# A change to a kernel

A Trainium2 kernel in raw Bass for eight cores. Each change is traced through the code before it is run; then its result is given, and at the end why.

## The inputs

From the reference program:

~~~python
D_MODEL = 1024
BATCH = 8
SEQ = 2048
DEPTH = 2
DEC_BATCH = 128
DEC_SEQ = 4
PAST_LEN = 16384
PAGE_SIZE = 128
EXPAND = 2
D_MIX = EXPAND * D_MODEL
D_A = D_MIX // 2
D_B = D_MIX - D_A
N_HEADS_A = 8
HEAD_DIM_A = D_A // N_HEADS_A
N_HEADS_B = 8
CONV_A_W = 31
CONV_B_W = 3
D_IN = 3 * D_A + 4 * D_B
RMS_EPS = 1e-6
LN_EPS = 1e-5
kernel_name = "hybrid_conformer_shortconv_decode_step"
def setup_inputs(seed: int = 0) -> dict:
    key = jax.random.key(seed)
    ks = jax.random.split(key, 14)
    f32 = jnp.float32
    x_prompt = jax.random.normal(ks[0], (BATCH, SEQ, D_MODEL), f32)
    x_sample = jax.random.normal(ks[1], (DEC_BATCH, DEC_SEQ, D_MODEL), f32)
    state_conv_a = 0.5 * jax.random.normal(ks[2], (DEPTH, DEC_BATCH, CONV_A_W - 1, D_A), f32)
    state_conv_b = 0.5 * jax.random.normal(ks[3], (DEPTH, DEC_BATCH, CONV_B_W - 1, D_B), f32)
    norm_g = 1.0 + 0.02 * jax.random.normal(ks[4], (DEPTH, D_MODEL), f32)
    w_in = jax.random.normal(ks[5], (DEPTH, D_MODEL, D_IN), f32) * D_MODEL ** -0.5
    conv_a_w = jax.random.normal(ks[6], (DEPTH, CONV_A_W, D_A), f32) * CONV_A_W ** -0.5
    conv_a_b = 0.01 * jax.random.normal(ks[7], (DEPTH, D_A), f32)
    ln_a_g = 1.0 + 0.02 * jax.random.normal(ks[8], (DEPTH, D_A), f32)
    ln_a_b = 0.01 * jax.random.normal(ks[9], (DEPTH, D_A), f32)
    conv_b_w = jax.random.normal(ks[10], (DEPTH, CONV_B_W, D_B), f32) * CONV_B_W ** -0.5
    w_out = jax.random.normal(ks[11], (DEPTH, D_MIX, D_MODEL), f32) * D_MIX ** -0.5
    final_g = 1.0 + 0.02 * jax.random.normal(ks[12], (D_MODEL,), f32)
    return {"x_prompt": x_prompt, "x_sample": x_sample,
            "state_conv_a": state_conv_a, "state_conv_b": state_conv_b,
            "norm_g": norm_g, "w_in": w_in, "conv_a_w": conv_a_w, "conv_a_b": conv_a_b,
            "ln_a_g": ln_a_g, "ln_a_b": ln_a_b, "conv_b_w": conv_b_w, "w_out": w_out,
            "final_g": final_g}
~~~

## The kernel

This version passes the check below. Parts that the changes do not touch are left out, as marked.

~~~python
from contextlib import ExitStack
import numpy as np
import concourse.bass as bass
import concourse.mybir as mybir
from concourse.bass_utils import run_bass_kernel_spmd
F32 = mybir.dt.float32
BF16 = mybir.dt.bfloat16
AF = mybir.ActivationFunctionType
ALU = mybir.AluOpType
N_CORES = 8
D = 1024
DEPTH = 2
SEQ = 2048
NS = 16
DS = 4
NSD = NS * DS
T = SEQ + NSD
KC = 8
WA = 31
WB = 3
RMS_EPS = 1e-6
LN_EPS = 1e-5
BLOCKS = [(0, 424), (424, 424), (848, 424), (1272, 424), (1696, 416)]
NB = len(BLOCKS)
BW = 424
NPL = SEQ - BLOCKS[-1][0]
NW = 10
HP = 16
HQ = NPL // 2
QN = SEQ // 2
UQ = HP + QN
UHN = (WA - 1) * NS
USW = NS * (WA - 1 + DS)
NM = 4
NT = 8
RW = BW + 4 * (NM - 1)
NR = 2
NSQ = 4
VHN = (WB - 1) * NS
VSW = NS * (WB - 1 + DS)
A, B = "A", "B"
class Rot:
    def __init__(self, ids):
        self.ids = list(ids)
        self.i = 0
    def next(self):
        v = self.ids[self.i % len(self.ids)]
        self.i += 1
        return v
def weight_order():
    order, at = [], {}
# ... lines 52 to 66 left out
W_ORDER, W_AT = weight_order()
# ... lines 68 to 80 left out
W_USER = weight_user()
def plan():
    out = []
    th, tt, d2, ac, rr, banks = Rot(range(2)), Rot(range(2)), Rot(range(2)), Rot(range(2)), Rot(range(3)), Rot(range(8))
    w = {"loaded": 0, "dead": 0}
    def add(what, *key, at=None):
        out.append((what, key, at))
    def wload(n, gate=None):
        for _ in range(n):
            if w["loaded"] < len(W_ORDER) and w["loaded"] < w["dead"] + NW:
                add("wload", w["loaded"], at=gate)
                w["loaded"] += 1
    def wneed(i):
        wload(i - w["loaded"])
    def squares(n, b):
        for kp in range(4):
            add("sq", n, b, kp)
    def sums(n, b, bank):
        for kp in range(4):
            add("ss", n, b, kp, at=bank)
    def root(n, b):
        add("rr", n, b, at=rr.next())
    def stats(n, b, bank):
        squares(n, b)
        sums(n, b, bank)
        root(n, b)
    def apply(n, b, ks=range(KC)):
        for k in ks:
            add("ha", n, b, k)
    def final(b, ks, split=False):
        for k in ks:
            if split:
                add("fscale", b, k)
                add("fmul", b, k)
            else:
                add("fin", b, k)
            if k % 2:
                add("ystore", b, k // 2)
    def norm(n, b, ks):
        if n < DEPTH:
            apply(n, b, ks)
        else:
            final(b, ks)
    def conv(h, p, bk):
        for half in range(2):
            add("conv", h, p, half, at=bk[half])
        for half in range(2):
            add("cast", h, p, half, at=bk[half])
    bd = {}
    def mean(h, b, bank):
        add("mean", h, b, at=bank)
        add("d2", h, b, at=(bank, d2.next()))
        bd[h, b] = bank
    def var(h, b, bank):
        add("var", h, b, at=bank)
    def rstd(h, b, bank):
        add("rstd", h, b, at=(bank, 2 if b == NB - 1 else b % 2))
    tt_of = {}
    def norm_tt(h, b):
        tt_of[h, b] = tt.next()
        add("tt", h, b, at=(bd[h, b], tt_of[h, b]))
    def silu(h, b):
        add("silu", h, b, at=tt_of[h, b])
    def y(h, b):
        add("y", h, b, at=tt_of[h, b])
    th_of = {}
    def tanh(h, b, bank):
        th_of[h, b] = th.next()
        add("tanh", h, b, at=(bank, th_of[h, b]))
    def glu(h, b, bank):
        add("u", h, b, at=(bank, th_of[h, b]))
        add("copy", h, b)
# ... lines 153 to 217 left out
    def late_single(b, prev2):
        if b == 0 and prev2 is not None:
            norm_tt(prev2, 4)
            silu(prev2, 4)
    def out_block(o, b, next_bank, hook=None):
        for m in range(KC):
            bk = next_bank()
            add("out", o, b, m, at=bk)
            add("add", o, b, m, at=bk)
            if hook is not None:
                hook(m)
    def samples(h):
        j = h % 8
        w["dead"] += 3
        if j == 7:
            wload(1)
        add("samp", h, 0)
        wload(1 if j == 7 else 2)
        add("samp", h, 1)
        if j < 7:
            add("hista", h + 1)
# ... lines 239 to 242 left out
        def gate(b):
            add("gate", 0, b, at=bk[b][0])
        def value_z(b):
            add("val", 0, b, at=bk[b][1])
            add("z", 0, b, at=bk[b][2])
        def evac(b):
            tanh(0, b, bk[b][0])
            glu(0, b, bk[b][1])
            add("sz", 0, b, at=bk[b][2])
# ... lines 252 to 280 left out
        wload(1, gate=("u", 0, 3))
# ... lines 282 to 299 left out
    def a_step(h, b, cur, prev, prev2):
        l, j = divmod(h, 8)
        sg, sv, sz = step_banks[b]
        def extra(at):
            if h == 1 and b == 0:
                if at == 0:
                    norm_tt(0, 0)
                    norm_tt(0, 1)
                elif at == 1:
                    silu(0, 0)
                    silu(0, 1)
                elif at == 2:
                    y(0, 0)
                    y(0, 1)
            if h == 8:
                if b < 3 and at == 2:
                    apply(1, b + 2)
                if b == 0 and at == 1:
                    squares(1, 4)
                elif b == 0 and at == 3:
                    sums(1, 4, 6)
                    root(1, 4)
        pipe(0, b, cur, prev, prev2)
        extra(0)
        add("gate", h, b, at=sg)
        tanh(h, b, sg)
        pipe(1, b, cur, prev, prev2)
        late_single(b, prev2)
        extra(1)
        add("val", h, b, at=sv)
        glu(h, b, sv)
        pipe(2, b, cur, prev, prev2)
# ... lines 332 to 340 left out
    pend = []
    def taps(h, b, acc):
        add("taps", h, b, at=acc)
    def flush():
        while pend:
            h, b = pend.pop(0)
            acc = ac.next()
            taps(h, b, acc)
            add("yb", h, b, at=acc)
    def b_step(h, b, first, mid=None):
        l, j = divmod(h, 8)
        last = b == NB - 1
        prev = 8 * l + 7
        if first:
            bz, bg, bc, bh = ((2, 3, 0, 1), (0, 1, 2, 3), (0, 1, 2, 3), (2, 3, 0, 1), (0, 1, 2, 3))[b]
            pipe(0, b, None, prev, prev - 1)
        else:
            bz, bg = banks.next(), banks.next()
        add("bz", h, b, at=bz)
        if b == 2:
            add("bhist", h)
        if first:
            pipe(1, b, None, prev, prev - 1)
        add("szb", h, b, at=bz)
        if first:
            late_single(b, prev - 1)
        add("bg", h, b, at=bg)
        add("gbz", h, b, at=bg)
        if first:
            pipe(2, b, None, prev, prev - 1)
        if pend and pend[0][1] % 2:
            flush()
        if not first:
            bc = banks.next()
        slot = th.next()
        add("bc", h, b, at=bc)
        add("cg", h, b, at=(bc, slot))
        if mid is not None:
            mid()
        if not first:
            bh = banks.next()
        add("bh", h, b, at=bh)
        if first:
            pipe(3, b, None, prev, prev - 1)
        add("v", h, b, at=(bh, slot))
        if not first:
            flush()
        pend.append((h, b))
        if last and not first:
            flush()
    add("consts")
    wload(1)
    wload(2, gate=("x", 0, 3))
    add("um")
    wload(2)
    b0_rot = ((2, 3, 6, 7, 0, 1), (0, 1, 4, 5, 6, 7, 2, 3), (0, 1, 4, 5, 2, 3), (2, 3, 4, 5, 0, 1), (0, 1, 4, 5, 6, 7, 2, 3))
    out_rot = ((0, 2, 3, 1), (1, 0, 2, 1, 0, 2, 3, 2), (3, 1, 0, 2), (0, 3, 2, 1), (2, 3, 1, 2, 3, 1, 0, 3))
    for l in range(DEPTH):
        for j in range(8):
            h = 8 * l + j
# ... lines 401 to 421 left out
        for j in range(8):
            h = 8 * l + j
            o = {0: 1, 3: 2, 7: 3}.get(j)
            wneed(W_AT[B, l, j] + (8 if o else 4))
            if j == 6 and l + 1 < DEPTH:
                add("prep", 8)
            if l == 0 and j == 1:
                add("cw_a", 1)
            if l == 0 and j in (1, 4):
                add("oacopy", j // 4)
            n = l + 1
            end = n == DEPTH
            def out_norm(b):
                if j == 7 and b == 1:
                    stats(n, 0, banks.next())
                def hook(m):
                    if j != 7 or b == 0:
                        return
                    if b == 1 and m >= 4:
                        norm(n, 0, [2 * m - 8, 2 * m - 7])
                    elif b in (2, 3) and m == 1:
                        stats(n, b - 1, banks.next())
                        if end:
                            final(b - 1, range(4), True)
                    elif b == 4 and m == 0:
                        squares(n, 3)
                        if end:
                            final(2, range(4, KC), True)
                    elif b == 4 and m == 4:
                        sums(n, 3, banks.next())
                        root(n, 3)
                        if end:
                            final(3, range(4), True)
                out_block(4 * l + o, b, banks.next, hook)
                if j == 7 and b == 3 and end:
                    final(1, range(4, KC))
                elif j == 7 and b == 4:
                    norm(n, 3 if end else 1, range(4 if end else 0, KC))
            for b in range(NB):
                if j == 0:
                    b_step(h, b, True)
                    if b == NB - 1:
                        w["dead"] += 4
                    wload(4)
                    out_block(4 * l + o, b, Rot(b0_rot[b]).next)
                    if b == 1:
                        add("astore", l)
                    if b % 2:
                        hp, bp = pend.pop(0)
                        acc = ac.next()
                        taps(hp, bp, acc)
                        add("yb", hp, bp, at=acc)
                    elif b == NB - 1:
                        flush()
                else:
                    b_step(h, b, False, (lambda: out_norm(b - 2)) if o and b >= 2 else None)
                    if b == NB - 1:
                        w["dead"] += 4
                    wload(4)
            if j == 7:
                add("bstore", l)
            if o and j:
                out_norm(NB - 2)
                out_norm(NB - 1)
            if o:
                w["dead"] += 4
    stats(DEPTH, NB - 1, banks.next())
    final(NB - 1, range(KC))
    return out
PLAN = plan()
SIGNALS = {"taps": lambda h, b: 7 if b == NB - 1 else 3, "rr": lambda n, b: 2, "rstd": lambda h, b: 2,
           "samp": lambda h, half: 6,
           "u": lambda h, b: 4 if b == NB - 1 else 1, "v": lambda h, b: 4 if b == NB - 1 else 1}
def counts():
    table, total = {}, {}
    for what, key, _ in PLAN:
        total[what] = total.get(what, 0) + SIGNALS.get(what, lambda *k: 1)(*key)
        table[(what, *key)] = total[what]
    return table
COUNT = counts()
RR_SLOT = {key: at for what, key, at in PLAN if what == "rr"}
RR_BANK = {(key[0], key[1]): at for what, key, at in PLAN if what == "ss"}
D2_SLOT = {key: at[1] for what, key, at in PLAN if what == "d2"}
class Once:
    def __init__(self, engine):
        self.engine = engine
        self.seen = {}
    def wait_ge(self, sem, value):
        if self.seen.get(sem.num, 0) < value:
            self.engine.wait_ge(sem, value)
            self.seen[sem.num] = value
def build_nc():
    nc = bass.Bass("TRN2", target_bir_lowering=False)
    es = ExitStack()
    def din(name, shape, dt=F32):
        return nc.dram_tensor(name, list(shape), dt, kind="ExternalInput").ap()
    def dout(name, shape, dt=F32):
        return nc.dram_tensor(name, list(shape), dt, kind="ExternalOutput").ap()
# ... lines 520 to 536 left out
    def sb(name, shape, dt):
        return es.enter_context(nc.sbuf_tensor(name, list(shape), dt))
    x_sb = sb("x_sb", [128, KC, T], F32)
    h_sb = sb("h_sb", [128, KC, T], BF16)
# ... lines 541 to 548 left out
    sq = sb("sq", [128, NSQ, 2, BW], BF16)
# ... lines 550 to 553 left out
    rstd_t = sb("rstd_t", [128, 3, BW], F32)
    tt_t = sb("tt_t", [128, 2, BW], F32)
    acc = sb("acc", [128, 2, BW], F32)
# ... lines 557 to 566 left out
    vecs = sb("vecs_sb", [128, 72], F32)
# ... lines 568 to 570 left out
    psum = es.enter_context(nc.psum_tensor("ps", [128, 8, 512], F32))
    stage_sem = {what: es.enter_context(nc.semaphore("s_" + what)) for what in dict.fromkeys(s[0] for s in PLAN)}
    def dma_sem(name):
        return es.enter_context(nc.semaphore("d_" + name))
# ... lines 575 to 578 left out
    vecs_in, cmat_in, cwa_in, cwb_in, histb_in, um_in = [dma_sem(n) for n in ("vecs", "cmat", "cwa", "cwb", "histb", "um")]
    y_out = [dma_sem(f"y{q}") for q in range(4)]
    a_out, b_out, copy_out = dma_sem("a_out"), dma_sem("b_out"), dma_sem("copy_out")
    def done(what, *key, less=0):
        return stage_sem[what], COUNT[(what, *key)] - less
    def weight(i):
        return w_in[i % NW], 16 * (i // NW + 1)
    def copied(h, p):
        n = 3 * h + p
        return rep_in[n % NR], 128 * (n // NR + 1)
    def bank(i, n):
        return psum[:, i, 0:n]
    def sz_slot(h, b):
        return b if b < NB - 1 else NB - 1 + h % 2
    def cols(b):
        return BLOCKS[b]
    def bias_of(h):
        return cbias[:, h:h + 1]
    def finals(b):
        return [(f, b, k) for k in range(KC) for f in ("fin", "fmul") if (f, b, k) in COUNT]
    def tensor(e):
        pe = Once(e)
        emptied = {}
        def claim(bk):
            if bk in emptied:
                pe.wait_ge(*done(*emptied[bk]))
        def project(i, l, b, bk, what):
            c0, n = cols(b)
            slot = i % NW
            pe.wait_ge(*weight(i))
            claim(bk)
            for k in range(KC):
                pe.wait_ge(*done("ha", l, b, k))
                mm = e.matmul(bank(bk, n), lhsT=wsl[:, slot, k * 128:(k + 1) * 128], rhs=h_sb[:, k, c0:c0 + n],
                              start=(k == 0), stop=(k == KC - 1))
            mm.then_inc(stage_sem[what], 1)
        for what, key, at in PLAN:
            if what == "ss":
                n, b, kp = key
                nb = cols(b)[1]
                pe.wait_ge(*done("consts"))
                if kp == 0:
                    claim(at)
                pe.wait_ge(*done("sq", n, b, kp))
                for i in range(2):
                    mm = e.matmul(bank(at, nb), lhsT=ones_s[:], rhs=sq[:, kp, i, 0:nb],
# ... lines 625 to 627 left out
            elif what == "bias":
                claim(at)
                pe.wait_ge(cmat_in, 16)
                pe.wait_ge(vecs_in, 16)
                e.matmul(psum[:, at, 0:16], lhsT=cmat[:, 0:128], rhs=vecs[:, 16:32], start=True, stop=True).then_inc(stage_sem["bias"], 1)
                emptied[at] = ("cbias",)
            elif what in ("gate", "val", "z"):
# ... lines 635 to 657 left out
            elif what == "mean":
# ... lines 659 to 669 left out
                if single:
                    pe.wait_ge(*done("cmat16"))
                    pe.wait_ge(*done("samp", h, 1))
                    mm = e.matmul(psum[:, at, NPL:cols(b)[1]], lhsT=cmat16[:], rhs=cbs[:], start=False, stop=True, skip_group_check=True)
                mm.then_inc(stage_sem["mean"], 1)
                emptied[at] = ("tt", h, b)
            elif what == "var":
                h, b = key
                nb = cols(b)[1]
                claim(at)
                pe.wait_ge(*done("d2", h, b))
                e.matmul(bank(at, nb), lhsT=ones_v[:], rhs=d2[:, D2_SLOT[h, b], 0:nb], start=True, stop=True).then_inc(stage_sem["var"], 1)
                emptied[at] = ("rstd", h, b)
            elif what == "out":
# ... lines 684 to 688 left out
                for kk in range(4):
                    pe.wait_ge(*weight(i0 + kk))
                    pe.wait_ge(*done("y" if part < 2 else "yb", 8 * l + 4 * (part % 2) + kk, b))
                for kk in range(4):
                    mm = e.matmul(bank(at, n), lhsT=wsl[:, (i0 + kk) % NW, m * 128:(m + 1) * 128], rhs=y_sb[:, kk, c0:c0 + n],
                                  start=(kk == 0), stop=(kk == 3))
                mm.then_inc(stage_sem["out"], 1)
                emptied[at] = ("add", o, b, m)
    def scalar(e):
        act = Once(e)
        root_free, th_free, sz_free, d2_free = {}, {}, {}, {}
        for what, key, at in PLAN:
            if what == "consts":
                e.dma_start(out=vecs[:], in_=vecs_d).then_inc(vecs_in, 16)
                e.dma_start(out=cmat[:], in_=cmat_d).then_inc(cmat_in, 16)
            elif what == "cw_a":
                l, = key
                if l:
                    act.wait_ge(*done("prep", 8 * l - 1))
                e.dma_start(out=cw_a[:], in_=cw_a_d[:, l]).then_inc(cwa_in, 16)
            elif what == "cw_b":
# ... lines 710 to 715 left out
            elif what == "cbias":
                act.wait_ge(*done("bias"))
                e.activation(out=cbias[:], in_=psum[:, at, 0:16], func=AF.Copy).then_inc(stage_sem["cbias"], 1)
            elif what == "sq":
                n, b, kp = key
                c0, nb = cols(b)
                if n == 0:
                    act.wait_ge(x_in[b][kp], 16)
                else:
                    act.wait_ge(*done("add", 4 * n - 1, b, 2 * kp))
                    act.wait_ge(*done("add", 4 * n - 1, b, 2 * kp + 1))
                if b:
                    act.wait_ge(*done("ss", n, b - 1, kp))
                elif n:
                    act.wait_ge(*done("samp", 8 * n - 1, 1))
                e.activation(out=sq[:, kp, :, 0:nb], in_=x_sb[:, 2 * kp:2 * kp + 2, c0:c0 + nb], func=AF.Square).then_inc(stage_sem["sq"], 1)
            elif what == "rr":
                n, b = key
                nb = cols(b)[1]
                act.wait_ge(*done("ss", n, b, 3))
                for reader in root_free.get(at, ()):
                    act.wait_ge(*done(*reader))
                e.activation(out=rstd_t[:, at, 0:nb], in_=bank(RR_BANK[n, b], nb), func=AF.Ln, bias=RMS_EPS).then_inc(stage_sem["rr"], 1)
                act.wait_ge(*done("rr", n, b, less=1))
                e.activation(out=rstd_t[:, at, 0:nb], in_=rstd_t[:, at, 0:nb], func=AF.Exp, scale=-0.5).then_inc(stage_sem["rr"], 1)
                root_free[at] = [("ha", n, b, KC - 1)] if n < DEPTH else finals(b)
            elif what == "tanh":
                h, b = key
                bk, slot = at
                n = cols(b)[1]
                act.wait_ge(*done("gate", h, b))
                if slot in th_free:
                    act.wait_ge(*done(*th_free[slot]))
                e.activation(out=th_t[:, slot, 0:n], in_=bank(bk, n), func=AF.Tanh, scale=0.5).then_inc(stage_sem["tanh"], 1)
                th_free[slot] = ("u", h, b)
            elif what == "cg":
                h, b = key
                bk, slot = at
                n = cols(b)[1]
                act.wait_ge(*done("bc", h, b))
                act.wait_ge(*done(*th_free[slot]))
                e.activation(out=th_t[:, slot, 0:n], in_=bank(bk, n), func=AF.Copy).then_inc(stage_sem["cg"], 1)
                th_free[slot] = ("v", h, b)
            elif what in ("sz", "szb"):
                h, b = key
                n = cols(b)[1]
                slot = sz_slot(h, b)
                act.wait_ge(*done("z" if what == "sz" else "bz", h, b))
                if slot in sz_free:
                    act.wait_ge(*done(*sz_free[slot]))
                e.activation(out=sz_t[:, slot, 0:n], in_=bank(at, n), func=AF.Silu).then_inc(stage_sem[what], 1)
                sz_free[slot] = ("y" if what == "sz" else "yb", h, b)
            elif what == "d2":
                h, b = key
                bk, slot = at
                n = cols(b)[1]
                act.wait_ge(*done("mean", h, b))
                act.wait_ge(*done("cbias"))
                if slot in d2_free:
                    act.wait_ge(*done(*d2_free[slot]))
                e.activation(out=d2[:, slot, 0:n], in_=bank(bk, n), func=AF.Square, bias=bias_of(h)).then_inc(stage_sem["d2"], 1)
                d2_free[slot] = ("var", h, b)
            elif what == "rstd":
                h, b = key
                bk, slot = at
                n = cols(b)[1]
                act.wait_ge(*done("var", h, b))
                for reader in root_free.get(slot, ()):
                    act.wait_ge(*done(*reader))
                e.activation(out=rstd_t[:, slot, 0:n], in_=bank(bk, n), func=AF.Ln, bias=LN_EPS).then_inc(stage_sem["rstd"], 1)
                act.wait_ge(*done("rstd", h, b, less=1))
                e.activation(out=rstd_t[:, slot, 0:n], in_=rstd_t[:, slot, 0:n], func=AF.Exp, scale=-0.5).then_inc(stage_sem["rstd"], 1)
                root_free[slot] = [("tt", h, b)]
            elif what == "silu":
                h, b = key
                n = cols(b)[1]
                act.wait_ge(vecs_in, 16)
                act.wait_ge(*done("tt", h, b))
                e.activation(out=tt_t[:, at, 0:n], in_=tt_t[:, at, 0:n], func=AF.Silu,
                             scale=vecs[:, 32 + h:33 + h], bias=vecs[:, 48 + h:49 + h]).then_inc(stage_sem["silu"], 1)
            elif what == "fscale":
                b, k = key
                c0, n = cols(b)
                act.wait_ge(*done("sq", DEPTH, b, 3))
                e.activation(out=x_sb[:, k, c0:c0 + n], in_=x_sb[:, k, c0:c0 + n], func=AF.Copy,
                             scale=vecs[:, 64 + k:65 + k]).then_inc(stage_sem["fscale"], 1)
    def vector(e):
        dve = Once(e)
        tt_free, acc_free = {}, {}
        for what, key, at in PLAN:
# ... lines 806 to 812 left out
            elif what == "ha":
                n, b, k = key
                c0, nb = cols(b)
                dve.wait_ge(vecs_in, 16)
                dve.wait_ge(*done("rr", n, b))
                if n == 0:
                    dve.wait_ge(x_in[b][k // 2], 16)
# ... lines 820 to 822 left out
                e.scalar_tensor_tensor(out=h_sb[:, k, c0:c0 + nb], in0=x_sb[:, k, c0:c0 + nb], scalar=vecs[:, 8 * n + k:8 * n + k + 1],
                                       in1=rstd_t[:, slot, 0:nb], op0=ALU.mult, op1=ALU.mult).then_inc(stage_sem["ha"], 1)
            elif what == "fin":
                b, k = key
# ... lines 827 to 831 left out
                                       in1=rstd_t[:, slot, 0:n], op0=ALU.mult, op1=ALU.mult).then_inc(stage_sem["fin"], 1)
# ... lines 833 to 850 left out
            elif what == "u":
# ... lines 852 to 866 left out
                e.scalar_tensor_tensor(out=ubuf[:, :, q0:q0 + HQ], in0=th_t[:, slot, 0:NPL].rearrange("r (p q) -> r p q", p=2), scalar=1.0,
                                       in1=bank(bk, NPL).rearrange("r (p q) -> r p q", p=2),
                                       op0=ALU.add, op1=ALU.mult).then_inc(stage_sem["u"], 1)
                if h:
                    dve.wait_ge(*done("samp", h - 1, 1))
                e.scalar_tensor_tensor(out=usam[:, UHN:USW], in0=th_t[:, slot, NPL:n], scalar=1.0, in1=psum[:, bk, NPL:n],
                                       op0=ALU.add, op1=ALU.mult).then_inc(stage_sem["u"], 1)
                if l:
                    dve.wait_ge(b_out, 32 * l)
                e.scalar_tensor_tensor(out=oa_t[:, j, 0:hw], in0=th_t[:, slot, HQ - hw:HQ], scalar=1.0, in1=psum[:, bk, HQ - hw:HQ],
                                       op0=ALU.add, op1=ALU.mult).then_inc(stage_sem["u"], 1)
                e.scalar_tensor_tensor(out=oa_t[:, j, hw:], in0=th_t[:, slot, NPL - hw:n], scalar=1.0, in1=psum[:, bk, NPL - hw:n],
                                       op0=ALU.add, op1=ALU.mult).then_inc(stage_sem["u"], 1)
            elif what == "cast":
                h, p, half = key
# ... lines 882 to 887 left out
                e.tensor_copy(cb[:, half, 0:n], bank(at, n)).then_inc(stage_sem["cast"], 1)
            elif what == "tt":
                h, b = key
                bk, slot = at
                n = cols(b)[1]
                dve.wait_ge(*done("cbias"))
                dve.wait_ge(*done("rstd", h, b))
                if slot in tt_free:
                    dve.wait_ge(*done(*tt_free[slot]))
                rs = 2 if b == NB - 1 else b % 2
                e.scalar_tensor_tensor(out=tt_t[:, slot, 0:n], in0=bank(bk, n), scalar=bias_of(h), in1=rstd_t[:, rs, 0:n],
                                       op0=ALU.add, op1=ALU.mult).then_inc(stage_sem["tt"], 1)
                tt_free[slot] = ("y", h, b)
            elif what == "y":
                h, b = key
                l, j = divmod(h, 8)
                c0, n = cols(b)
                dve.wait_ge(*done("silu", h, b))
                dve.wait_ge(*done("sz", h, b))
                o = 4 * l + j // 4
                if o:
                    dve.wait_ge(*done("out", o - 1, b, KC - 1))
                e.tensor_tensor(out=y_sb[:, j % 4, c0:c0 + n], in0=tt_t[:, at, 0:n], in1=sz_t[:, sz_slot(h, b), 0:n],
                                op=ALU.mult).then_inc(stage_sem["y"], 1)
            elif what == "add":
                o, b, m = key
                c0, n = cols(b)
                dve.wait_ge(*done("out", o, b, m))
                e.tensor_tensor(out=x_sb[:, m, c0:c0 + n], in0=x_sb[:, m, c0:c0 + n], in1=bank(at, n), op=ALU.add).then_inc(stage_sem["add"], 1)
            elif what == "astore":
                l, = key
# ... lines 919 to 933 left out
            elif what == "v":
# ... lines 935 to 944 left out
                if b < NB - 1:
                    e.tensor_tensor(out=ubuf[:, b % 2, q0:q0 + n], in0=bank(bk, n), in1=th_t[:, slot, 0:n], op=ALU.mult).then_inc(stage_sem["v"], 1)
                    continue
                e.tensor_tensor(out=ubuf[:, :, q0:q0 + HQ], in0=bank(bk, NPL).rearrange("r (p q) -> r p q", p=2),
                                in1=th_t[:, slot, 0:NPL].rearrange("r (p q) -> r p q", p=2), op=ALU.mult).then_inc(stage_sem["v"], 1)
                e.tensor_tensor(out=vsam[:, VHN:], in0=psum[:, bk, NPL:n], in1=th_t[:, slot, NPL:n], op=ALU.mult).then_inc(stage_sem["v"], 1)
                dve.wait_ge(a_out, 32 * (l + 1))
                e.tensor_tensor(out=ob_t[:, j, 0:1], in0=psum[:, bk, HQ - 1:HQ], in1=th_t[:, slot, HQ - 1:HQ], op=ALU.mult).then_inc(stage_sem["v"], 1)
                e.tensor_tensor(out=ob_t[:, j, 1:], in0=psum[:, bk, NPL - 1:n], in1=th_t[:, slot, NPL - 1:n], op=ALU.mult).then_inc(stage_sem["v"], 1)
            elif what == "taps":
                h, b = key
# ... lines 956 to 959 left out
                def tap(out, v, k, step):
                    wcol = cw_b[:, l, j, k:k + 1]
                    if k == 0:
                        ins = e.tensor_scalar_mul(out=out, in0=v, scalar1=wcol)
                    else:
                        dve.wait_ge(*done("taps", h, b, less=SIGNALS["taps"](h, b) - step))
                        ins = e.scalar_tensor_tensor(out=out, in0=v, scalar=wcol, in1=out, op0=ALU.mult, op1=ALU.add)
                    ins.then_inc(stage_sem["taps"], 1)
                dve.wait_ge(cwb_in, 16)
                if at in acc_free:
                    dve.wait_ge(*done(*acc_free[at]))
                acc_free[at] = ("yb", h, b)
                dve.wait_ge(*done("v", h, b, less=3 if b == NB - 1 else 0))
                if b == NB - 1:
                    a3 = ac[:, 0:NPL].rearrange("r (p q) -> r p q", p=2)
                    tap(a3, ubuf[:, :, q0 - 1:q0 - 1 + HQ], 0, 0)
                    tap(a3, ubuf[:, :, q0:q0 + HQ], 2, 1)
                    tap(ac[:, 0:HQ], ubuf[:, 1, q0 - 1:q0 - 1 + HQ], 1, 2)
                    tap(ac[:, HQ:NPL], ubuf[:, 0, q0:q0 + HQ], 1, 3)
# ... lines 979 to 990 left out
            elif what == "yb":
# ... lines 992 to 995 left out
                dve.wait_ge(*done("gbz", h, b))
                dve.wait_ge(*done("out", 4 * l + 1 + j // 4, b, KC - 1))
                e.tensor_tensor(out=y_sb[:, j % 4, c0:c0 + n], in0=acc[:, at, 0:n], in1=sz_t[:, sz_slot(h, b), 0:n],
                                op=ALU.mult).then_inc(stage_sem["yb"], 1)
    def gpsimd(e):
        pool = Once(e)
        for what, key, at in PLAN:
# ... lines 1003 to 1015 left out
            elif what == "samp":
# ... lines 1017 to 1019 left out
                if half == 0:
                    pool.wait_ge(hista_in[h % 2], 16 * (h // 2 + 1))
                    pool.wait_ge(*done("hist", h))
                    pool.wait_ge(*done("u", h, NB - 1, less=2))
                    if h % 8 == 0:
                        pool.wait_ge(*done("ss", h // 8, NB - 1, 3))
                if half or h:
                    pool.wait_ge(*done("samp", h - 1 + half, 1 - half))
                e.tensor_tensor(
                    out=prod[:, :, :], in0=bass.AP(u.tensor, u.offset, [list(u.ap[0]), [NS, WA], [1, 32]]),
                    in1=hista[:, h % 2, UHN:UHN + WA].unsqueeze(2).broadcast_to([128, WA, 32]), op=ALU.mult).then_inc(stage_sem["samp"], 1)
                n = WA
                step = 1
                while n > 2:
                    m = (n + 1) // 2
                    pool.wait_ge(*done("samp", h, half, less=6 - step))
                    e.tensor_tensor(out=prod[:, 0:n - m, :], in0=prod[:, 0:n - m, :], in1=prod[:, m:n, :], op=ALU.add).then_inc(stage_sem["samp"], 1)
                    n = m
                    step += 1
                pool.wait_ge(*done("samp", h, half, less=1))
                if h and half == 0:
                    pool.wait_ge(*done("mean", h - 1, NB - 1))
                e.tensor_tensor(out=cbs[:, t0:t0 + 32], in0=prod[:, 0, :], in1=prod[:, 1, :], op=ALU.add).then_inc(stage_sem["samp"], 1)
            elif what == "fmul":
                b, k = key
                c0, n = cols(b)
                pool.wait_ge(*done("fscale", b, k))
                pool.wait_ge(*done("rr", DEPTH, b))
                slot = RR_SLOT[DEPTH, b]
                e.tensor_tensor(out=x_sb[:, k, c0:c0 + n], in0=x_sb[:, k, c0:c0 + n], in1=rstd_t[:, slot, 0:n], op=ALU.mult).then_inc(stage_sem["fmul"], 1)
    def sync(e):
        sp = Once(e)
        for b, (c0, n) in enumerate(BLOCKS):
            for q in range(4):
                e.dma_start(out=x_sb[:, 2 * q:2 * q + 2, c0:c0 + n], in_=xT[:, 2 * q:2 * q + 2, c0:c0 + n]).then_inc(x_in[b][q], 16)
        for what, key, at in PLAN:
            if what == "copy":
# ... lines 1057 to 1060 left out
                slot = (3 * h + p) % NR
                sp.wait_ge(*done("u", h, b, less=3 if last else 0))
                if b % 2 == 0 and 3 * h + p >= NR:
                    hp, pp = divmod(3 * h + p - NR, 3)
                    sp.wait_ge(*done("conv", hp, pp, 1))
                for i in ((0, 1) if last else (b % 2,)):
                    for sh in range(4):
# ... lines 1068 to 1070 left out
            elif what == "hista":
                h, = key
                if h > 1:
                    sp.wait_ge(*done("samp", h - 2, 1))
                e.dma_start(out=hista[:, h % 2, :], in_=hist_a_d[:, h // 8, h % 8]).then_inc(hista_in[h % 2], 16)
            elif what == "astore":
                l, = key
                sp.wait_ge(*done("astore", l))
                e.dma_start(out=oa_p[:, l], in_=oa_t[:, :, 0:WA - 1]).then_inc(a_out, 16)
                e.dma_start(out=oa_new[:, l], in_=oa_t[:, :, WA - 1:]).then_inc(a_out, 16)
            elif what == "bstore":
                l, = key
                sp.wait_ge(*done("v", 8 * l + 7, NB - 1))
                e.dma_start(out=ob_p[:, l], in_=ob_t[:, :, 0:WB - 1]).then_inc(b_out, 16)
                e.dma_start(out=ob_new[:, l], in_=ob_t[:, :, WB - 1:]).then_inc(b_out, 16)
            elif what == "ystore":
                b, q = key
                c0, n = cols(b)
                for k in (2 * q, 2 * q + 1):
                    sp.wait_ge(*done("fmul" if ("fmul", b, k) in COUNT else "fin", b, k))
                e.dma_start(out=y_fm[:, 2 * q:2 * q + 2, c0:c0 + n], in_=x_sb[:, 2 * q:2 * q + 2, c0:c0 + n]).then_inc(y_out[q], 16)
        for q in range(4):
            sp.wait_ge(y_out[q], 16 * NB)
        sp.wait_ge(a_out, 32 * DEPTH)
        sp.wait_ge(b_out, 32 * DEPTH)
        sp.wait_ge(copy_out, 16 * DEPTH)
    block = es.enter_context(nc.Block())
    block.tensor(tensor)
    block.scalar(scalar)
# ... lines 1100 to 1104 left out
_NC_CACHE = {}
def _get_nc():
    if "nc" not in _NC_CACHE:
        _NC_CACHE["nc"] = build_nc()
    return _NC_CACHE["nc"]
def _prep_shared(norm_g, w_in, conv_a_w, conv_a_b, ln_a_g, ln_a_b, conv_b_w, w_out, final_g):
# ... lines 1111 to 1131 left out
    def pv(v):
        return np.asarray(v, f).reshape(-1, 8, 128).transpose(2, 0, 1).reshape(128, -1)
    vecs = np.ascontiguousarray(np.concatenate(
        [pv(norm_g), pv(conv_a_b), pv(ln_a_g), pv(ln_a_b), pv(np.asarray(final_g, f)[None])], axis=1))
    cmat = np.zeros((128, 160), f)
    cmat[:, 0:128] = np.eye(128, dtype=f) - f(1.0 / 128)
    cmat[:, 128:160] = 0.5 * np.tile(np.repeat(np.eye(16, dtype=f), 2, axis=1), (8, 1))
    return dict(w_in_r=w_in_r, w_out_r=w_out_r, cw_a=cw_a, cw_b=cw_b, vecs=vecs, cmat=cmat, um=um)
def _token_order():
    order = []
    for b in range(0, NB, 2):
        c0 = BLOCKS[b][0]
        c1 = c0 + 2 * BW if b + 1 < NB else SEQ
        order += list(range(c0, c1, 2)) + list(range(c0 + 1, c1, 2))
    return np.asarray(order + list(range(SEQ, T)))
# ... lines 1147 to 1195 left out
~~~

## The check

Each version is built for the chip and then run in the instruction-level simulator with its race detector on. The run must end, and the outputs must be finite and agree with the reference within bounds. A version can fail by a data race, a semaphore race, a deadlock, NaN or inf, wrong values, a read of memory that it has not written, or a refusal by the build. The simulator fills memory that was never written with NaN and refuses most reads of bytes that still belong to an earlier tile.

## Change 1, to the kernel above

~~~diff
--- before.py
+++ after.py
@@ -107,20 +107,22 @@
     def apply(n, b, ks=range(KC)):
         for k in ks:
             add("ha", n, b, k)
-    def final(b, ks, split=False):
+    temps = Rot(range(4))
+    def apply_split(n, b, ks):
         for k in ks:
-            if split:
-                add("fscale", b, k)
-                add("fmul", b, k)
-            else:
-                add("fin", b, k)
-            if k % 2:
-                add("ystore", b, k // 2)
-    def norm(n, b, ks):
-        if n < DEPTH:
-            apply(n, b, ks)
-        else:
-            final(b, ks)
+            slot = temps.next()
+            add("hscale", n, b, k, at=slot)
+            add("hmul", n, b, k, at=slot)
+    def final(b, ks):
+        for k in ks:
+            add("fin", b, k)
+    def final_split(b, ks):
+        for k in ks:
+            add("fscale", b, k)
+            add("fmul", b, k)
+    def store(b):
+        for q in range(4):
+            add("ystore", b, q)
     def conv(h, p, bk):
         for half in range(2):
             add("conv", h, p, half, at=bk[half])
@@ -312,13 +314,22 @@
                     y(0, 0)
                     y(0, 1)
             if h == 8:
-                if b < 3 and at == 2:
-                    apply(1, b + 2)
-                if b == 0 and at == 1:
-                    squares(1, 4)
+                if b == 0 and at == 2:
+                    apply(1, 2, range(2))
                 elif b == 0 and at == 3:
                     sums(1, 4, 6)
+                elif b == 1 and at == 0:
+                    apply(1, 2, range(2, 5))
+                elif b == 1 and at == 1:
                     root(1, 4)
+                    apply_split(1, 3, range(5, KC))
+                elif b == 1 and at == 2:
+                    apply(1, 3, range(2))
+                elif b == 2 and at == 0:
+                    apply(1, 3, range(2, 5))
+                    apply_split(1, 4, range(5, KC))
+                elif b == 2 and at == 2:
+                    apply(1, 4, range(5))
         pipe(0, b, cur, prev, prev2)
         extra(0)
         add("gate", h, b, at=sg)
@@ -347,7 +358,7 @@
             acc = ac.next()
             taps(h, b, acc)
             add("yb", h, b, at=acc)
-    def b_step(h, b, first, mid=None):
+    def b_step(h, b, first, mid=None, pre=None):
         l, j = divmod(h, 8)
         last = b == NB - 1
         prev = 8 * l + 7
@@ -370,6 +381,8 @@
             pipe(2, b, None, prev, prev - 1)
         if pend and pend[0][1] % 2:
             flush()
+        if pre is not None:
+            pre()
         if not first:
             bc = banks.next()
         slot = th.next()
@@ -388,6 +401,65 @@
         pend.append((h, b))
         if last and not first:
             flush()
+    def last_head(l):
+        h, o, n = 8 * l + 7, 4 * l + 3, l + 1
+        end = n == DEPTH
+        def sums_root(b):
+            sums(n, b, banks.next())
+            root(n, b)
+        for b in range(NB):
+            def mid():
+                out_block(o, b - 2, banks.next)
+                squares(n, b - 2)
+            b_step(h, b, False, mid if b >= 2 else None, (lambda: sums_root(b - 3)) if b >= 3 else None)
+            if b == NB - 1:
+                w["dead"] += 4
+            wload(4)
+            if end and b == 3:
+                final_split(0, range(4, KC))
+                final(0, range(2))
+            elif end and b == 4:
+                final(0, range(2, 4))
+                store(0)
+                final_split(1, range(3, KC))
+            elif b == 3:
+                apply_split(n, 0, range(6, KC))
+                apply(n, 0, range(3))
+            elif b == 4:
+                apply(n, 0, range(3, 6))
+                apply_split(n, 1, range(5, KC))
+        add("bstore", l)
+        if end:
+            out_block(o, 3, banks.next, lambda m: sums_root(2) if m == 3 else None)
+            squares(n, 3)
+            final(1, range(3))
+            store(1)
+            final_split(2, range(3, KC))
+            def hook(m):
+                if m == 3:
+                    final(2, range(3))
+                    store(2)
+                if m == 4:
+                    sums_root(3)
+                    final_split(3, range(6, KC))
+                if m % 2:
+                    add("sq", n, 4, m // 2)
+            out_block(o, 4, banks.next, hook)
+            sums(n, 4, banks.next())
+            final(3, range(6))
+            store(3)
+            root(n, 4)
+            final(4, range(6))
+            final_split(4, range(6, KC))
+            store(4)
+        else:
+            out_block(o, 3, banks.next, lambda m: sums_root(2) if m == 3 else None)
+            squares(n, 3)
+            out_block(o, 4, banks.next, lambda m: sums_root(3) if m == 4 else None)
+            apply_split(n, 2, range(5, KC))
+            apply(n, 1, range(5))
+            squares(n, 4)
+        w["dead"] += 4
     add("consts")
     wload(1)
     wload(2, gate=("x", 0, 3))
@@ -429,34 +501,9 @@
                 add("cw_a", 1)
             if l == 0 and j in (1, 4):
                 add("oacopy", j // 4)
-            n = l + 1
-            end = n == DEPTH
-            def out_norm(b):
-                if j == 7 and b == 1:
-                    stats(n, 0, banks.next())
-                def hook(m):
-                    if j != 7 or b == 0:
-                        return
-                    if b == 1 and m >= 4:
-                        norm(n, 0, [2 * m - 8, 2 * m - 7])
-                    elif b in (2, 3) and m == 1:
-                        stats(n, b - 1, banks.next())
-                        if end:
-                            final(b - 1, range(4), True)
-                    elif b == 4 and m == 0:
-                        squares(n, 3)
-                        if end:
-                            final(2, range(4, KC), True)
-                    elif b == 4 and m == 4:
-                        sums(n, 3, banks.next())
-                        root(n, 3)
-                        if end:
-                            final(3, range(4), True)
-                out_block(4 * l + o, b, banks.next, hook)
-                if j == 7 and b == 3 and end:
-                    final(1, range(4, KC))
-                elif j == 7 and b == 4:
-                    norm(n, 3 if end else 1, range(4 if end else 0, KC))
+            if j == 7:
+                last_head(l)
+                continue
             for b in range(NB):
                 if j == 0:
                     b_step(h, b, True)
@@ -474,19 +521,15 @@
                     elif b == NB - 1:
                         flush()
                 else:
-                    b_step(h, b, False, (lambda: out_norm(b - 2)) if o and b >= 2 else None)
+                    b_step(h, b, False, (lambda: out_block(4 * l + o, b - 2, banks.next)) if o and b >= 2 else None)
                     if b == NB - 1:
                         w["dead"] += 4
                     wload(4)
-            if j == 7:
-                add("bstore", l)
             if o and j:
-                out_norm(NB - 2)
-                out_norm(NB - 1)
+                out_block(4 * l + o, NB - 2, banks.next)
+                out_block(4 * l + o, NB - 1, banks.next)
             if o:
                 w["dead"] += 4
-    stats(DEPTH, NB - 1, banks.next())
-    final(NB - 1, range(KC))
     return out
 PLAN = plan()
 SIGNALS = {"taps": lambda h, b: 7 if b == NB - 1 else 3, "rr": lambda n, b: 2, "rstd": lambda h, b: 2,
@@ -594,8 +637,14 @@
         return BLOCKS[b]
     def bias_of(h):
         return cbias[:, h:h + 1]
-    def finals(b):
-        return [(f, b, k) for k in range(KC) for f in ("fin", "fmul") if (f, b, k) in COUNT]
+    def final_of(b, k):
+        return ("fin", b, k) if ("fin", b, k) in COUNT else ("fmul", b, k)
+    def row_of(n, b, k):
+        return ("ha", n, b, k) if ("ha", n, b, k) in COUNT else ("hmul", n, b, k)
+    def root_readers(n, b):
+        return [row_of(n, b, k) if n < DEPTH else final_of(b, k) for k in range(KC)]
+    def temp(slot, n):
+        return acc[:, slot, 0:n] if slot < 2 else tt_t[:, slot - 2, 0:n]
     def tensor(e):
         pe = Once(e)
         emptied = {}
@@ -608,7 +657,7 @@
             pe.wait_ge(*weight(i))
             claim(bk)
             for k in range(KC):
-                pe.wait_ge(*done("ha", l, b, k))
+                pe.wait_ge(*done(*row_of(l, b, k)))
                 mm = e.matmul(bank(bk, n), lhsT=wsl[:, slot, k * 128:(k + 1) * 128], rhs=h_sb[:, k, c0:c0 + n],
                               start=(k == 0), stop=(k == KC - 1))
             mm.then_inc(stage_sem[what], 1)
@@ -696,7 +745,7 @@
                 emptied[at] = ("add", o, b, m)
     def scalar(e):
         act = Once(e)
-        root_free, th_free, sz_free, d2_free = {}, {}, {}, {}
+        root_free, th_free, sz_free, d2_free, temp_free = {}, {}, {}, {}, {}
         for what, key, at in PLAN:
             if what == "consts":
                 e.dma_start(out=vecs[:], in_=vecs_d).then_inc(vecs_in, 16)
@@ -738,7 +787,7 @@
                 e.activation(out=rstd_t[:, at, 0:nb], in_=bank(RR_BANK[n, b], nb), func=AF.Ln, bias=RMS_EPS).then_inc(stage_sem["rr"], 1)
                 act.wait_ge(*done("rr", n, b, less=1))
                 e.activation(out=rstd_t[:, at, 0:nb], in_=rstd_t[:, at, 0:nb], func=AF.Exp, scale=-0.5).then_inc(stage_sem["rr"], 1)
-                root_free[at] = [("ha", n, b, KC - 1)] if n < DEPTH else finals(b)
+                root_free[at] = root_readers(n, b)
             elif what == "tanh":
                 h, b = key
                 bk, slot = at
@@ -793,6 +842,17 @@
                 act.wait_ge(*done("tt", h, b))
                 e.activation(out=tt_t[:, at, 0:n], in_=tt_t[:, at, 0:n], func=AF.Silu,
                              scale=vecs[:, 32 + h:33 + h], bias=vecs[:, 48 + h:49 + h]).then_inc(stage_sem["silu"], 1)
+            elif what == "hscale":
+                n, b, k = key
+                c0, nb = cols(b)
+                act.wait_ge(*done("add", 4 * n - 1, b, k))
+                act.wait_ge(*done("yb", 8 * n - 1, NB - 1))
+                act.wait_ge(*done("y", 8 * n - 1, NB - 1))
+                if at in temp_free:
+                    act.wait_ge(*done(*temp_free[at]))
+                e.activation(out=temp(at, nb), in_=x_sb[:, k, c0:c0 + nb], func=AF.Copy,
+                             scale=vecs[:, 8 * n + k:8 * n + k + 1]).then_inc(stage_sem["hscale"], 1)
+                temp_free[at] = ("hmul", n, b, k)
             elif what == "fscale":
                 b, k = key
                 c0, n = cols(b)
@@ -894,6 +954,8 @@
                 dve.wait_ge(*done("rstd", h, b))
                 if slot in tt_free:
                     dve.wait_ge(*done(*tt_free[slot]))
+                if h >= 8:
+                    dve.wait_ge(*done("hmul", 1, NB - 1, KC - 1))
                 rs = 2 if b == NB - 1 else b % 2
                 e.scalar_tensor_tensor(out=tt_t[:, slot, 0:n], in0=bank(bk, n), scalar=bias_of(h), in1=rstd_t[:, rs, 0:n],
                                        op0=ALU.add, op1=ALU.mult).then_inc(stage_sem["tt"], 1)
@@ -966,6 +1028,8 @@
                         ins = e.scalar_tensor_tensor(out=out, in0=v, scalar=wcol, in1=out, op0=ALU.mult, op1=ALU.add)
                     ins.then_inc(stage_sem["taps"], 1)
                 dve.wait_ge(cwb_in, 16)
+                if h >= 8:
+                    dve.wait_ge(*done("hmul", 1, NB - 1, KC - 1))
                 if at in acc_free:
                     dve.wait_ge(*done(*acc_free[at]))
                 acc_free[at] = ("yb", h, b)
@@ -1040,6 +1104,13 @@
                 if h and half == 0:
                     pool.wait_ge(*done("mean", h - 1, NB - 1))
                 e.tensor_tensor(out=cbs[:, t0:t0 + 32], in0=prod[:, 0, :], in1=prod[:, 1, :], op=ALU.add).then_inc(stage_sem["samp"], 1)
+            elif what == "hmul":
+                n, b, k = key
+                c0, nb = cols(b)
+                pool.wait_ge(*done("hscale", n, b, k))
+                pool.wait_ge(*done("rr", n, b))
+                e.tensor_tensor(out=h_sb[:, k, c0:c0 + nb], in0=temp(at, nb), in1=rstd_t[:, RR_SLOT[n, b], 0:nb],
+                                op=ALU.mult).then_inc(stage_sem["hmul"], 1)
             elif what == "fmul":
                 b, k = key
                 c0, n = cols(b)
@@ -1087,7 +1158,7 @@
                 b, q = key
                 c0, n = cols(b)
                 for k in (2 * q, 2 * q + 1):
-                    sp.wait_ge(*done("fmul" if ("fmul", b, k) in COUNT else "fin", b, k))
+                    sp.wait_ge(*done(*final_of(b, k)))
                 e.dma_start(out=y_fm[:, 2 * q:2 * q + 2, c0:c0 + n], in_=x_sb[:, 2 * q:2 * q + 2, c0:c0 + n]).then_inc(y_out[q], 16)
         for q in range(4):
             sp.wait_ge(y_out[q], 16 * NB)
~~~

### Trace

1. Hunks in order.
 - `final`/`norm` are replaced by `apply_split` (stages `hscale`, `hmul`, temp slots from `Rot(range(4))`), `final`, `final_split` and `store`.
 - `extra` for h == 8: the layer-1 norm of blocks 2 to 4 is spread over b = 0, 1, 2; `sums(1, 4, 6)` stays at b = 0, and `root(1, 4)` moves to b = 1.
 - `b_step` gains `pre`, called before the `bc` bank is taken.
 - New `last_head(l)` replaces the j == 7 path and `out_norm`.
 - `row_of`, `root_readers` and `temp` are added; temps lie in `acc` (slots 0, 1) and `tt_t` (slots 2, 3).
 - `project` waits on `row_of`; `root_free` takes all eight readers.
 - ACT gains `hscale`; DVE gains waits on `hmul` in `tt` and `taps`; Pool gains `hmul`; SP uses `final_of`.

2. New names and operands. `hscale` reads `x_sb` and `vecs` in SBUF and writes fp32 `acc` or `tt_t`. `hmul` reads that temp and `rstd_t` and writes bf16 `h_sb`. Pool touches only SBUF, so the Trainium skill's rule that GpSimd has no PSUM access (PSUM, rule 3) is kept. Width: `temp(at, nb)` is at most 424 columns, equal to BW. The semaphores `s_hscale` and `s_hmul` come out of the plan's stage names through `stage_sem`. No new SBUF tensor is added, so there is no space to sum.

3. Are the root slots safe? `rr.next()` gives n = 0: 0,1,2,0,1; n = 1: 2,0,1,2,0; n = 2: 1,2,0,1,2.
 - rr(1,3) uses slot 2 after rr(1,0), whose readers are ha(1,0,0..5) and hmul(1,0,6..7). All stand earlier in the plan.
 - rr(1,4) uses slot 0 after rr(1,1), with readers ha(1,1,0..4) and hmul(1,1,5..7), also earlier.
 - rr(2,4) uses slot 2 after rr(2,1), with readers fin(1,0..2) and fmul(1,3..7), earlier.
 `for reader in root_free.get(at, ())` covers each, so the slots hold.

4. The `sq` chain: sq(n,b,kp) waits on ss(n,b-1,kp). In `last_head`, squares of b-2 come in `mid` at step b, and sums of b-3 come in `pre` at step b, before that `mid`. For b = 3, ss(1,0) precedes sq(1,1). For the tail, `sums_root(2)` in out block 3 precedes `squares(n, 3)`, and `sums_root(3)` precedes `squares(n, 4)`. In the end layer, sq(2,4,kp) starts at m = 1, before `sums_root(3)` at m = 4: does ACT then block on ss(2,3,0)? sq(2,4,0) on ACT waits for ss(2,3,0) on PE, and that, behind out(7,4,0..4) on PE, waits for sq(2,3,0), earlier on ACT, plus its bank claim. The bank's last user is eight bank takes back, emptied by an `add` on DVE. DVE meets only `fin(2,0..2)` at m = 3, needing rr(2,2), earlier on ACT. No cycle shows there.

5. Next `hscale`, whose temps borrow `acc` and `tt_t`. The guard is
 `act.wait_ge(*done("yb", 8 * n - 1, NB - 1))` and `act.wait_ge(*done("y", 8 * n - 1, NB - 1))`.
 For n = 1 these are yb(7,4) and y(7,4). The y(7,4) stage belongs to the last A head of layer 0, drained during b_step(0, ·, True), so it is long past. yb(7,4) is the last B head's last block: 8 heads times 5 blocks give COUNT 40 on `s_yb`, one increment each.

6. Where does the plan first place `hscale`? In `last_head(0)`, `end` is False, and at b == 3 after `b_step(7, 3, ...)` comes `apply_split(n, 0, range(6, KC))`, giving hscale(1,0,6) on temp slot 0 and hscale(1,0,7) on slot 1. Only then does the loop reach b = 4, and `b_step(7, 4, ...)` adds bz, szb(7,4), bg, gbz(7,4), sums and root of block 1, bc, cg(7,4), the out block of block 2, bh, v(7,4), and through `if last and not first: flush()` taps(7,4) and yb(7,4). So the wait for 40 sits in ACT's stream ahead of szb(7,4), rr(1,1) and cg(7,4).

7. Can `s_yb` reach 40 while ACT is stopped there? Only `yb` increments it, on DVE in plan order; with yb(7,3) done it stands at 39 at most. yb(7,4) needs:
 - `dve.wait_ge(*done("gbz", h, b))`, whose stage works on the silu gate that szb(7,4) puts in `sz_t`; the gbz body lies in the left-out lines, so its wait is not quoted;
 - taps(7,4), which waits `done("v", h, b, less=3 ...)`; v(7,4) reads `th_t[:, slot, ...]`, the slot that cg(7,4) fills on ACT (v's own wait lines are left out).
 szb(7,4) and cg(7,4) are ACT instructions behind the blocked wait. The Trainium skill (TensorE) gives ACT as strict FIFO, and a wait stands in the sequencer's stream, so nothing after it starts.

8. Does the hidden part leave a way out? Progress without those waits would need gbz and v to read `sz_t` and `th_t` with no ordering against ACT, which a race check would have refused in the version that passes. The plan edges themselves are unchanged for these stages. `Once` skips a wait only when an equal or larger value was already seen on that semaphore by ACT. The largest earlier ACT wait on `s_yb` comes from `sz_free` of szb up to (7,3), below 40, so the wait is issued. The cycle is: ACT hscale(1,0,6) → DVE yb(7,4) → DVE v(7,4) and gbz(7,4) → ACT cg(7,4) and szb(7,4), behind hscale on ACT.

9. Would a different reading of the key help, such as `yb` of an earlier head? `8 * n - 1` with n = 1 is 7, and `done` takes COUNT[("yb", 7, 4)]; `last_head(0)` has h = 7. The key is that head. The second placement, `apply_split(n, 1, range(5, KC))` at b == 4, comes after yb(7,4) and would be satisfied; only the b == 3 placement is too early.

10. Remaining places, briefly. `taps` and `tt` for h >= 8 wait on hmul(1,4,7), planned at h = 8, b = 2, before any layer-1 taps; layer-1 tt of head 8 belongs to a later pipe stage, whose lines are partly left out. Moving `root(1, 4)` behind gate(8,1) leaves bank 6 held longer; `step_banks` is left out, so that stays open, but it is met later than step 8.

11. Weighing: the wait cycle of step 8 exists on every schedule, since it rests on ACT program order and a count only DVE can supply. It comes before any layer-1 output is computed. Nothing earlier in the run was found to race or misread. The forecast is a deadlock in the last B head of layer 0, with ACT waiting for `s_yb` to reach 40.

Verdict before the run: it deadlocks (chance of passing: 3 in 100).

### Result

The version deadlocked.

~~~text
DeadlockException: Deadlock detected!
simulate(): machine quiescent with 5 timeline(s) still parked — deadlock:
  Core 0: ACT waits for DVE, DVE waits for ACT.
  Core 0: ACT is stuck at I-10263 (EventSemaphore, just before kernel.py:853): s_yb (Sem145) is 38 and must be >= 40. DVE I-12893 (TensorTensor, kernel.py:1062) would add 1, but comes 10 instructions after I-12883, where DVE is stuck; 41 more instructions would add to it.
  Core 0: DVE is stuck at I-12883 (EventSemaphore, just before kernel.py:995): s_szb (Sem136) is 39 and must be >= 40. ACT I-10267 (Activation, kernel.py:815) would add 1, but comes 4 instructions after I-10263, where ACT is stuck; 40 more instructions would add to it.
  Core 0: PL is stuck at I-15052 (EventSemaphore, just before kernel.py:1112): s_hscale (Sem148) is 0 and must be >= 1. ACT I-10264 (Activation, kernel.py:853) would add 1, but comes 1 instruction after I-10263, where ACT is stuck; 13 more instructions would add to it.
  Core 0: SP is stuck at I-15779 (EventSemaphore, just before kernel.py:1155): s_v (Sem142) is 60 and must be >= 64. DVE I-12912 (TensorTensor, kernel.py:1010) would add 1, but comes 29 instructions after I-12883, where DVE is stuck; 67 more instructions would add to it.
  Core 0: PE is stuck at I-4581 (EventSemaphore, just before kernel.py:742): s_szb (Sem136) is 39 and must be >= 40. ACT I-10267 (Activation, kernel.py:815) would add 1, but comes 4 instructions after I-10263, where ACT is stuck; 40 more instructions would add to it.
~~~

## Trying a fix

Steps 6 to 8 found this cycle: ACT needs `s_yb` 40 (it is 38), DVE needs `s_szb` 40 (it is 39). Taps(7,3) and taps(7,4) still need `acc`; both `tt_t` slots are free. The early temps must use `tt_t`, and only `acc` temps need the `yb` wait.

~~~diff
--- before.py
+++ after.py
@@ -108,5 +108,5 @@
         for k in ks:
             add("ha", n, b, k)
-    temps = Rot(range(4))
+    temps = Rot((2, 3, 0, 1))
     def apply_split(n, b, ks):
         for k in ks:
@@ -847,5 +847,6 @@
                 c0, nb = cols(b)
                 act.wait_ge(*done("add", 4 * n - 1, b, k))
-                act.wait_ge(*done("yb", 8 * n - 1, NB - 1))
+                if at < 2:
+                    act.wait_ge(*done("yb", 8 * n - 1, NB - 1))
                 act.wait_ge(*done("y", 8 * n - 1, NB - 1))
                 if at in temp_free:
~~~

hscale(1,0,6) and hscale(1,0,7) now use slots 2 and 3 and wait only for y(7,4), long past. Slot 0 first comes at b == 4, after yb(7,4) in the plan, and slot reuse still waits for `hmul`. No count or space changes. The risk left is a hidden second fault: bank 6 is now held from `sums(1, 4, 6)` until the later `root(1, 4)`, and `step_banks` is left out. A pass is more likely than not. Chance of passing: 76 in 100.

The patched version passed the check.

The run confirms that the cycle is gone and that the placement of bank 6 completes in the simulator; the patched version was not run on a chip. The patch cures the fault and keeps every moved stage of the change. It gives up little: the first block 1 temp, in slot 0, still waits for yb(7,4), as the change had it. No other printed place needs mending. The two hunks were not tested apart; by the code neither is enough alone, since the new slot order with the old wait, or the old slot order with the narrowed wait, still holds ACT at hscale(1,0,6) for yb(7,4). The try's words "wait only for y(7,4)" are too narrow: hscale(1,0,6) and hscale(1,0,7) also wait for add(3,0,6) and add(3,0,7), which DVE meets in the out block of step b == 2. That y(7,4) is long past rests on the pipe lines that are left out; the run bears out that this wait is met.

## Why change 1 failed

Rule, from the code and the message: an in-order engine must not wait for a count whose producer needs that engine's later work. The skill's TensorE page gives ScalarE a strict FIFO queue.

Before the change nothing borrowed `acc` or `tt_t` for the norm: `ha` on DVE wrote `h_sb` straight from `x_sb` and `rstd_t`, so ACT had no `hscale` and no such wait for yb(7,4). A chip would hang too, by the same stream order (not run).

The trace in hindsight. The forecast was right. Steps 6 to 8 decided it.

Step 7's bound "with yb(7,3) done it stands at 39 at most" holds but is loose: the plan puts yb(7,3) after gbz(7,4), in the flush under `if pend and pend[0][1] % 2`, and DVE likely stops at gbz(7,4), so yb(7,3) does not run and the count stays at 38. Step 6's list of `b_step(7, 4, ...)` omits taps(7,3) and yb(7,3), and the squares of block 2.

Step 7 left gbz's wait open because its body is left out, and step 8 argued it indirectly; the message bears it out, with DVE waiting for `s_szb`. Step 10's doubt about bank 6 brought no failure in the patched version, which keeps that placement.

To carry over. When a stage that borrows another stage's buffer is moved earlier in a shared plan, check whether the release it waits for is produced only after later instructions of the same in-order engine; here, give the early stages slots that are already free, and make each slot wait for the last user of the buffer it lies in: `yb` for `acc`, `y` for `tt_t`.
